# A change to a kernel

A Trainium2 kernel in Tile for eight cores. Each change is traced through the code before it is run; then its result is given, and at the end why.

## The inputs

From the reference program:

~~~python
D_MODEL = 1024
BATCH = 1
SEQ = 256
DEPTH = 1
CHUNK = 64
N_ATTN_HEADS = 8
HEAD_DIM = 64
D_ATTN = N_ATTN_HEADS * HEAD_DIM
LEFT_CHUNKS = 8
BAND = (LEFT_CHUNKS + 1) * CHUNK
REL_MAX = 128
REL_MIN = -(CHUNK - 1)
N_REL = REL_MAX - REL_MIN + 1
D_CONV = D_MODEL - D_ATTN
CONV_WIDTH = 31
D_MIX = D_ATTN + D_CONV
D_IN_COLS = 3 * D_ATTN + 2 * D_CONV
N_EXPERTS = 32
TOP_K = 4
D_EXPERT = D_MODEL
SWIGLU_ALPHA = 1.702
SWIGLU_LIMIT = 7.0
RMS_EPS = 1e-5
LN_EPS = 1e-5
kernel_name = "hymba_conformer_chunkattn_moe_block"
_drawn_inputs = setup_float32
def setup_float32(seed: int = 0) -> dict:
    key = jax.random.key(0)
    ks = jax.random.split(key, 20)
    f32 = jnp.float32
    L = DEPTH
    def nrm(k, shape, scale):
        return scale * jax.random.normal(k, shape, f32)
    return {
        "x": nrm(ks[0], (BATCH, SEQ, D_MODEL), 1.0),
        "norm_mix_g": 1.0 + nrm(ks[1], (L, D_MODEL), 0.02),
        "w_in": nrm(ks[2], (L, D_MODEL, D_IN_COLS), D_MODEL ** -0.5),
        "conv_dw_w": nrm(ks[3], (L, CONV_WIDTH, D_CONV), CONV_WIDTH ** -0.5),
        "conv_dw_b": nrm(ks[4], (L, D_CONV), 0.02),
        "conv_ln_g": 1.0 + nrm(ks[5], (L, D_CONV), 0.02),
        "conv_ln_b": nrm(ks[6], (L, D_CONV), 0.02),
        "rel_bias": nrm(ks[7], (L, N_ATTN_HEADS, N_REL), 0.1),
        "w_out": nrm(ks[8], (L, D_MIX, D_MODEL), D_MIX ** -0.5),
        "norm_ffn_g": 1.0 + nrm(ks[9], (L, D_MODEL), 0.02),
        "router_w": nrm(ks[10], (L, D_MODEL, N_EXPERTS), D_MODEL ** -0.5),
        "router_b": nrm(ks[11], (L, N_EXPERTS), 0.01),
        "exp_w_gate": nrm(ks[12], (L, N_EXPERTS, D_MODEL, D_EXPERT), D_MODEL ** -0.5),
        "exp_b_gate": nrm(ks[13], (L, N_EXPERTS, D_EXPERT), 0.02),
        "exp_w_up": nrm(ks[14], (L, N_EXPERTS, D_MODEL, D_EXPERT), D_MODEL ** -0.5),
        "exp_b_up": nrm(ks[15], (L, N_EXPERTS, D_EXPERT), 0.02),
        "exp_w_down": nrm(ks[16], (L, N_EXPERTS, D_EXPERT, D_MODEL), D_EXPERT ** -0.5),
        "exp_b_down": nrm(ks[17], (L, N_EXPERTS, D_MODEL), 0.02),
        "norm_final_g": 1.0 + nrm(ks[18], (D_MODEL,), 0.02),
    }
def setup_float32(seed=0):
    import zlib
    import numpy as np
    out = dict(_drawn_inputs(seed))
    spreads = {}
    factors = {'exp_b_gate': 6.565, 'exp_b_up': 8.0, 'exp_b_down': 6.317, 'norm_final_g': 2.904}
    for name, (base, spread) in spreads.items():
        noise = np.random.default_rng([zlib.crc32(name.encode()), seed]).standard_normal(out[name].shape)
        drawn = base * np.exp(spread * noise) if base else spread * noise
        out[name] = __import__('jax').numpy.asarray(drawn.astype(out[name].dtype))
    for name, factor in factors.items():
        out[name] = (out[name] * factor).astype(out[name].dtype)
    return out
def setup_inputs():
    return {k: jnp.asarray(v).astype(jnp.bfloat16) for k, v in setup_float32(0).items()}
~~~

## The kernel

This version passes the check below. Parts that the changes do not touch are left out, as marked.

~~~python
import concourse.bass as bass
import concourse.tile as tile
from concourse import mybir
ACT = mybir.ActivationFunctionType
OP = mybir.AluOpType
AX = mybir.AxisListType
BF = mybir.dt.bfloat16
F32 = mybir.dt.float32
F16 = mybir.dt.float16
GROUPS = [list(range(8))]
ALL = ("core_a", "core_b", "hbm")
CAP = 64
NE = 4
LIM = 7.0
def input_shard_spec():
    return {
        "w_in": (None, None, ALL),
        "conv_dw_w": (None, None, ALL),
        "conv_dw_b": (None, ALL),
        "conv_ln_g": (None, ALL),
        "conv_ln_b": (None, ALL),
        "rel_bias": (None, ALL, None),
        "exp_w_gate": (None, ALL, None, None),
        "exp_b_gate": (None, ALL, None),
        "exp_w_up": (None, ALL, None, None),
        "exp_b_up": (None, ALL, None),
        "exp_w_down": (None, ALL, None, None),
        "exp_b_down": (None, ALL, None),
    }
def kernel(tc: tile.TileContext, ins: dict, outs: list) -> None:
    nc = tc.nc
    out = outs[0]
    pe, dve, act, pool, sp = nc.tensor, nc.vector, nc.scalar, nc.gpsimd, nc.sync
    from contextlib import ExitStack
    with ExitStack() as stack:
        cst = stack.enter_context(tc.sbuf_pool(name="cst", bufs=1))
        wrk = stack.enter_context(tc.sbuf_pool(name="wrk", bufs=1))
        c4 = stack.enter_context(tc.sbuf_pool(name="c4", bufs=5))
        wp = stack.enter_context(tc.sbuf_pool(name="wp", bufs=8))
        ps = stack.enter_context(tc.psum_pool(name="ps", bufs=1))
        dr = stack.enter_context(tc.tile_pool(name="dr", bufs=1, space=bass.MemoryType.DRAM))
        def bank(k, dt=F32, name=None):
            return ps.tile([128, 512 if dt == F32 else 1024], dt, tag=f"b{k}", name=name or f"bank{k}")
        def big(name, dt=BF):
            return c4.tile([128, 2112], dt, tag="c4", name=name)
        seq = tc.keep_in_program_order
        neghalf = cst.tile([128, 2], F32, name="neghalf")
        dve.memset(neghalf[:], -0.5)
        warm = cst.tile([128, 1], F32, name="warm")
# ... lines 50 to 52 left out
        for t in range(2):
            sp.dma_start(out=xt[:, t, :], in_=ins["x"][0, t * 128:(t + 1) * 128, :])
        onesb = cst.tile([128, 128], BF, name="onesb")
        dve.memset(onesb[:], 1.0)
        pid = nc.partition_id()
        w_in = ins["w_in"][0].rearrange("(k p) c -> p k c", p=128)
        wi = wrk.tile([128, 8, 320], BF, tag="p5", name="wi")
        for i in range(4):
            sp.dma_start(out=wi[:, 2 * i:2 * i + 2, :], in_=w_in[:, 2 * i:2 * i + 2, :])
        wo = wrk.tile([128, 1024], BF, tag="p2d", name="wo")
        gm = wrk.tile([8, 128], BF, name="gm")
        cw = wrk.tile([32, 2, 64], BF, name="cw")
        Ed = dr.tile([1, 512], BF, name="Ed")
        Bm = wrk.tile([128, 256], BF, tag="Bm", name="Bm")
        rb_ = ins["rel_bias"][0, 0:1, :]
        def toeplitz(src, off, rows, cols):
            return bass.AP(src.tensor, src.offset + off, [[1, rows], [1, cols]])
        row = wrk.tile([1, 2432], BF, tag="row", name="row")
        R_FG, R_NG, R_LG, R_LB, R_RB, R_CB = 0, 1024, 2048, 2112, 2176, 2208
        ident = cst.tile([128, 128], BF, name="ident")
        identh = cst.tile([128, 128], F16, name="identh")
        identf = cst.tile([128, 128], F32, name="identf")
        pool.affine_select(out=identh[:], in_=onesb[:], compare_op=OP.is_equal, fill=0.0, base=0, pattern=[[-1, 128]], channel_multiplier=1)
        eps = cst.tile([128, 1], F32, name="eps")
        dve.memset(eps[:], 1e-5)
        dve.memset(cw[:], 0.0)
        pool.dma_start(out=gm[:], in_=ins["norm_mix_g"][0:1, :].rearrange("o (k p) -> (o k) p", p=128))
        pool.dma_start(out=cw[0:31, 0, :], in_=ins["conv_dw_w"][0])
        pool.dma_start(out=cw[1:32, 1, :], in_=ins["conv_dw_w"][0])
        dve.tensor_copy(out=ident[:], in_=identh[:])
        bg = wrk.tile([128, 128], BF, name="bg")
        bu = wrk.tile([128, 128], BF, name="bu")
        dve.memset(bg[:], 0.0)
        dve.memset(bu[:], 0.0)
        flip = cst.tile([128, 128], BF, name="flip")
        pool.affine_select(out=flip[:], in_=onesb[:], compare_op=OP.is_equal, fill=0.0, base=-127, pattern=[[1, 128]], channel_multiplier=1)
        bdn = wrk.tile([NE, 1024], BF, tag="p2e", name="bdn")
        hc = wrk.tile([128, 288], F16, name="hc")
        dve.memset(hc[:, 0:32], 0.0)
        def late_loads():
            yield lambda: sp.dma_start(out=Ed[0:1, 64:256], in_=ins["rel_bias"][0, 0:1, :])
            yield lambda: sp.dma_start(out=Ed[0:1, 0:64], in_=ins["rel_bias"][0, 0:1, 0:64])
            yield lambda: sp.dma_start(out=Ed[0:1, 256:384].unsqueeze(2), in_=ins["rel_bias"][0, 0:1, 191:192].unsqueeze(1).to_broadcast([1, 128, 1]))
            yield lambda: sp.dma_start(out=wo[0:64, :], in_=ins["w_out"][0, bass.ds(pid * 64, 64), :])
            yield lambda: sp.dma_start(out=row[0:1, R_CB:R_CB + 64], in_=ins["conv_dw_b"][0:1, :])
            yield lambda: sp.dma_start(out=Bm[:], in_=toeplitz(Ed[0:1, 0:384], 0, 128, 256))
            yield lambda: sp.dma_start(out=row[0:1, R_LG:R_LG + 64], in_=ins["conv_ln_g"][0:1, :])
            yield lambda: sp.dma_start(out=row[0:1, R_LB:R_LB + 64], in_=ins["conv_ln_b"][0:1, :])
            yield lambda: sp.dma_start(out=wo[64:128, :], in_=ins["w_out"][0, bass.ds(pid * 64 + 512, 64), :])
            yield lambda: sp.dma_start(out=bdn[:], in_=ins["exp_b_down"][0])
            yield lambda: sp.dma_start(out=bg[0:32, :], in_=ins["exp_b_gate"][0].rearrange("e (f p) -> (e f) p", p=128))
            yield lambda: sp.dma_start(out=bu[0:32, :], in_=ins["exp_b_up"][0].rearrange("e (f p) -> (e f) p", p=128))
        W = {}
        stream = []
        late = late_loads()
        def load_w(kind, e):
            t = wp.tile([128, 8, 1024], BF, tag="w", name=f"w_{kind}{e}")
            src = ins[{"g": "exp_w_gate", "u": "exp_w_up", "d": "exp_w_down"}[kind]][0, e]
            src = src.rearrange("(k p) f -> p k f", p=128)
            if (kind, e) == ("d", 3):
                cuts = [(slice(0, 8), slice(i * 256, (i + 1) * 256)) for i in range(3)]
                cuts += [(slice(a, b), slice(768, 1024)) for a, b in ((0, 4), (4, 6), (6, 8))]
            else:
                cuts = [(slice(i, i + 1), slice(0, 1024)) for i in range(8)]
            for ks, fs in cuts:
                d = sp.dma_start(out=t[:, ks, fs], in_=src[:, ks, fs])
                back = 4
                if len(stream) >= back:
                    tc.add_manual_dep(d.ins, stream[-back].ins.name, mybir.DependencyInfo(mybir.DependencyClass.Sync, mybir.DependencyReason.DATA), reason="pace the stream")
                stream.append(d)
                nxt = next(late, None)
                if nxt:
                    nxt()
            W[kind, e] = t
        ORDER = [(kind, e) for e in range(NE) for kind in "gu"] + [("d", e) for e in range(NE)]
        for kind, e in ORDER:
            load_w(kind, e)
        def heat(k, n):
            pj = bank(k, name="heat")
            for _ in range(n):
                seq(pe.matmul(pj[:, 0:512], lhsT=onesb[:], rhs=onesb[:].unsqueeze(1).to_broadcast([128, 4, 128]), start=True, stop=True))
        heat(7, 13)
        ss = wrk.tile([128, 4], F32, name="ss")
        junk = wrk.tile([128, 1024], BF, tag="p2a", name="junk")
        junk2 = wrk.tile([128, 1024], BF, tag="p2b", name="junk2")
# ... lines 138 to 141 left out
        ms = wrk.tile([128, 2], F32, name="ms")
        dve.tensor_tensor(out=ms[:], in0=ss[:, 0:2], in1=ss[:, 2:4], op=OP.add)
        dve.tensor_scalar(out=ms[:], in0=ms[:], scalar1=1.0 / 1024, scalar2=1e-5, op0=OP.mult, op1=OP.add)
        rs = wrk.tile([128, 2], F32, name="rs")
        seq(pool.tensor_tensor(out=rs[:], in0=ms[:], in1=neghalf[:], op=OP.pow))
        xs_ = big("xs", F16)
        xs = xs_[:, 0:2048].rearrange("p (t f) -> p t f", t=2)
        for h in range(2):
            for t in range(2):
                sl = slice(h * 512, (h + 1) * 512)
                seq(dve.tensor_scalar(out=xs[:, t, sl], in0=xt[:, t, sl], scalar1=rs[:, t:t + 1], scalar2=None, op0=OP.mult))
        seq(dve.tensor_copy(out=identf[:], in_=identh[:]))
        rwb = wrk.tile([128, 4, 64], BF, name="rwb")
        seq(pool.dma_start(out=row[0:1, R_FG:R_FG + 1024], in_=ins["norm_ffn_g"][0:1, :]))
        seq(pool.dma_start(out=row[0:1, R_NG:R_NG + 1024], in_=ins["norm_final_g"].rearrange("(o f) -> o f", o=1)))
        seq(pool.dma_start(out=row[0:1, R_RB:R_RB + 32], in_=ins["router_b"][0:1, :]))
        seq(pool.dma_start(out=rwb[:], in_=ins["router_w"][0].rearrange("(j m h) e -> m j (h e)", j=4, h=2)))
        utri = cst.tile([128, 128], BF, name="utri")
        pool.affine_select(out=utri[:], in_=onesb[:], compare_op=OP.is_gt, fill=0.0, base=0, pattern=[[1, 128]], channel_multiplier=-1)
        iotac = cst.tile([128, CAP], F32, name="iotac")
        pool.iota(iotac[:], pattern=[[1, CAP]], base=1, channel_multiplier=0, allow_small_or_imprecise_dtypes=True)
        pg = bank(6, BF)
        pe.transpose(pg[:, 0:8], gm[:], ident[0:8, 0:8])
        gT = wrk.tile([128, 8], F32, name="gT")
        act.copy(out=gT[:], in_=pg[:, 0:8])
        pw = bank(5, BF)
        pe.transpose(pw[:, 0:32], cw[:].rearrange("k s c -> k (s c)"), ident[0:32, 0:32])
        cwT = wrk.tile([128, 32], BF, name="cwT")
        act.mul(out=cwT[:], in_=pw[:, 0:32], mul=0.5)
        snd = big("snd", F16)
        pool.memset(snd[0:64, 0:2048], 0.0)
        hT = big("hT", F16)[:, 0:2048].rearrange("p (k n) -> p k n", k=8)
        for k in range(8):
# ... lines 175 to 182 left out
        for i, (c0, n) in enumerate(((0, 128), (128, 128), (256, 64))):
# ... lines 184 to 198 left out
        with tc.collective(replica_groups=GROUPS, shared_outs=[rcv[0:64, 0:2048]], sems=1, stream="sp") as cc:
# ... lines 200 to 202 left out
        id64 = wrk.tile([128, 64], BF, name="id64")
        with nc.allow_low_precision(reason="0/1 entries"):
            seq(dve.tensor_reduce(out=id64[:], in_=ident[:].rearrange("p (s c) -> p c s", s=2), axis=AX.X, op=OP.add))
        D = wrk.tile([128, 16, 64], BF, tag="p2c", name="D")
        seq(dve.tensor_tensor(out=D[:], in0=id64[:].unsqueeze(1).to_broadcast([128, 16, 64]),
                              in1=cwT[:].rearrange("p (u s) -> p u s", s=2)[:, :, 0:1].to_broadcast([128, 16, 64]), op=OP.mult))
        sel16 = wrk.tile([128, 16], BF, name="sel16")
        selT = wrk.tile([128, 2, 32], BF, name="selT")
        G32 = wrk.tile([128, 32], F32, name="G32")
        G = cst.tile([128, 4, 32], F32, name="G")
# ... lines 213 to 215 left out
        selown = wrk.tile([128, 2, 32], BF, name="selown")
# ... lines 217 to 221 left out
        seq(dve.tensor_reduce(out=G32[:], in_=identf[:].rearrange("p (j i) -> p i j", i=32), axis=AX.X, op=OP.add))
        pool.tensor_copy(out=G[:], in_=G32[:].unsqueeze(1).to_broadcast([128, 4, 32]))
        s32 = wrk.tile([32, 4], F32, name="s32")
        seq(dve.tensor_reduce(out=s32[:], in_=identf[0:32, 0:32].rearrange("p (r k) -> p k r", k=4), axis=AX.X, op=OP.add))
        seq(dve.tensor_scalar(out=s32[:], in0=s32[:], scalar1=1.0 / 512, scalar2=None, op0=OP.mult))
        selCB = wrk.tile([128, 2, 32], BF, name="selCB")
        with nc.allow_low_precision(reason="0/1 entries"):
            seq(dve.tensor_reduce(out=selCB[:], in_=ident[:].rearrange("p (s c i) -> p c i s", s=2, c=2), axis=AX.X, op=OP.add))
        def strip(i, lo=0, n=256):
            return rcv[0:64, bass.ds((pid + 8 * i) // 5 * 256 + lo, n)]
        pb = bank(0)
        for lo, n, src in ((0, 64, R_CB), (64, 64, R_LG), (128, 64, R_LB), (192, 32, R_RB)):
            pe.matmul(pb[:, lo:lo + n], lhsT=onesb[0:1, :], rhs=row[0:1, src:src + n], start=True, stop=True)
        qT = wrk.tile([64, 256], F16, tag="qT", name="qT")
        kT = wrk.tile([64, 256], F16, tag="kT", name="kT")
        seq(act.mul(out=qT[:], in_=strip(0), mul=0.125))
        seq(dve.tensor_copy(out=kT[:], in_=strip(1)))
        th = wrk.tile([64, 256], F32, tag="k1a", name="th")
        seq(act.activation(out=th[:], in_=strip(4), func=ACT.Tanh, scale=0.5))
        dve.scalar_tensor_tensor(out=hc[0:64, 30:286], in0=th[:], scalar=1.0, in1=strip(3), op0=OP.add, op1=OP.mult)
        dve.scalar_tensor_tensor(out=hc[64:128, 31:287], in0=th[:], scalar=1.0, in1=strip(3), op0=OP.add, op1=OP.mult)
        v = wrk.tile([128, 2, 64], F16, name="v")
# ... lines 244 to 253 left out
        nmx = wrk.tile([128, 2], F32, name="nmx")
        sm = wrk.tile([128, 2], F32, name="sm")
        P = wrk.tile([128, 384], F16, name="P")
        rsm = wrk.tile([128, 2], F32, name="rsm")
# ... lines 258 to 265 left out
        cbb = wrk.tile([128, 224], F32, name="cbb")
        act.copy(out=cbb[:, 0:64], in_=pb[:, 0:64])
        act.mul(out=cbb[:, 64:192], in_=pb[:, 64:192], mul=0.5)
        act.copy(out=cbb[:, 192:224], in_=pb[:, 192:224])
        def bc2(ap):
            return ap.unsqueeze(1).to_broadcast([128, 2, 64])
        cv = wrk.tile([128, 2, 64], F32, tag="cv", name="cv")
        dve.tensor_tensor(out=cv[:], in0=pcv[:, 0:128].rearrange("p (t c) -> p t c", t=2), in1=bc2(cbb[:, 0:64]), op=OP.add)
        cs = wrk.tile([128, 4], F32, name="cs")
        cq = wrk.tile([128, 2, 64], F32, tag="cq", name="cq")
        seq(dve.tensor_reduce(out=cs[:, 0:2], in_=cv[:], axis=AX.X, op=OP.add))
        seq(dve.tensor_tensor(out=cq[:], in0=cv[:], in1=cv[:], op=OP.mult))
        seq(dve.tensor_reduce(out=cs[:, 2:4], in_=cq[:], axis=AX.X, op=OP.add))
        pst = bank(6)
        seq(pe.transpose(pst[0:4, 0:128], cs[:], identf[:]))
        st = wrk.tile([4, 128], F32, name="st")
        seq(dve.tensor_copy(out=st[:], in_=pst[0:4, 0:128]))
        sta = wrk.tile([32, 128], F32, name="sta")
# ... lines 284 to 286 left out
        mix = wrk.tile([128, 2, 128], F16, name="mix")
# ... lines 288 to 290 left out
        PT = wrk.tile([128, 384], F16, name="PT")
        seq(dve.tensor_copy(out=PT[:], in_=ppt[:, 0:384]))
        seq(dve.reciprocal(out=rsm[:], in_=sm[:]))
# ... lines 294 to 299 left out
        gb = wrk.tile([128, 2, 64], F32, tag="gb", name="gb")
# ... lines 301 to 304 left out
        nmu = wrk.tile([128, 2], F32, name="nmu")
        dve.tensor_scalar(out=nmu[:], in0=pst2[:, 0:2], scalar1=-1.0, scalar2=None, op0=OP.mult)
        var = wrk.tile([128, 2], F32, name="var")
        seq(dve.tensor_tensor(out=var[:], in0=pst2[:, 0:2], in1=nmu[:], op=OP.mult))
        seq(dve.tensor_tensor(out=var[:], in0=var[:], in1=pst2[:, 2:4], op=OP.add))
        seq(dve.tensor_scalar(out=var[:], in0=var[:], scalar1=0.0, scalar2=1e-5, op0=OP.max, op1=OP.add))
        lrs = wrk.tile([128, 2], F32, name="lrs")
        seq(pool.tensor_tensor(out=lrs[:], in0=var[:], in1=neghalf[:], op=OP.pow))
        z = wrk.tile([128, 2, 64], F32, name="z")
# ... lines 314 to 317 left out
        zt = wrk.tile([128, 2, 64], F32, tag="zt", name="zt")
# ... lines 319 to 325 left out
        gL = wrk.tile([128, 2, 256], F32, name="gL")
        act.copy(out=gL[:].rearrange("p i c -> p (i c)"), in_=pgl[:])
# ... lines 328 to 335 left out
        mixT = wrk.tile([128, 256], F16, name="mixT")
        act.copy(out=mixT[:], in_=pmt[:, 0:256])
# ... lines 338 to 347 left out
        rw = wrk.tile([128, 4, 2, 32], F32, tag="rw", name="rw")
# ... lines 349 to 353 left out
        tL = wrk.tile([128, 256], F32, tag="k1b", name="tL")
# ... lines 355 to 358 left out
        sq = wrk.tile([128, 256], F32, tag="sq", name="sq")
        s1x = wrk.tile([128, 1], F32, name="s1x")
        act.activation(out=sq[:], in_=px2[:, 0:256], func=ACT.Square, accum_out=s1x[:])
        tT = wrk.tile([128, 2, 4, 32], F32, tag="k1c", name="tT")
# ... lines 363 to 368 left out
        s2x = wrk.tile([128, 1], F32, name="s2x")
        dve.tensor_scalar(out=s2x[:], in0=psb[:, 0:1], scalar1=1.0 / 1024, scalar2=1e-5, op0=OP.mult, op1=OP.add)
        r2 = wrk.tile([128, 1], F32, name="r2")
        seq(pool.tensor_tensor(out=r2[:], in0=s2x[:], in1=neghalf[:, 0:1], op=OP.pow))
        lg = wrk.tile([32, 32], F32, name="lg")
        dve.scalar_tensor_tensor(out=lg[:], in0=plg[0:32, 0:32], scalar=r2[0:32, :], in1=cbb[0:32, 192:224], op0=OP.mult, op1=OP.add)
        call = wrk.tile([128, 2, 32], F32, name="call")
# ... lines 376 to 379 left out
        town = wrk.tile([32, 1024], BF, name="town")
        for j in range(4):
            sl = slice(32 * j, 32 * j + 32)
            if j % 2:
                act.activation(out=town[:, j * 256:(j + 1) * 256], in_=tL[sl, :], func=ACT.Copy, scale=r2[sl, :])
            else:
                dve.tensor_scalar(out=town[:, j * 256:(j + 1) * 256], in0=tL[sl, :], scalar1=r2[sl, :], scalar2=None, op0=OP.mult)
        tall = big("tall")[:, 0:2048].rearrange("p (t f) -> p t f", t=2)
# ... lines 388 to 391 left out
        xhi = wrk.tile([128, 256], BF, tag="qT", name="xhi")
        xhl = wrk.tile([128, 256], BF, tag="kT", name="xhl")
        act.copy(out=xhi[64:128, :], in_=px2[64:128, 0:256])
        act.copy(out=xhl[0:64, :], in_=xhi[64:128, :])
        dve.tensor_tensor(out=xhl[64:128, :], in0=px2[64:128, 0:256], in1=xhi[64:128, :], op=OP.subtract)
        gCB = [wrk.tile([32, 256], BF, tag=("gb", "zt")[i], name=f"gCB{i}") for i in range(2)]
        for i in range(2):
            act.copy(out=gCB[i][:], in_=gL[64 + 32 * i:96 + 32 * i, 1, :])
        heat(5, 6)
        mine = call[:, :, bass.ds(pid * NE, NE)]
        m8 = wrk.tile([128, 2, 8], F32, name="m8")
        mask = wrk.tile([128, 2, NE], BF, name="mask")
# ... lines 404 to 408 left out
        pe.matmul(ppos[:, 0:NE], lhsT=utri[:], rhs=mask[:, 0, :], start=True, stop=True)
        pe.matmul(ppos[:, NE:2 * NE], lhsT=utri[:], rhs=mask[:, 1, :], start=True, stop=False)
        pe.matmul(ppos[:, NE:2 * NE], lhsT=onesb[:], rhs=mask[:, 0, :], start=False, stop=True)
        for t in range(2):
            pe.matmul(ppos[0:1, 8:8 + NE], lhsT=onesb[:, 0:1], rhs=mask[:, t, :], start=(t == 0), stop=(t == 1))
        pos = wrk.tile([128, 2, NE], F32, name="pos")
        dve.scalar_tensor_tensor(out=pos[:], in0=ppos[:, 0:2 * NE].rearrange("p (t e) -> p t e", t=2), scalar=1.0, in1=mask[:], op0=OP.add, op1=OP.mult)
        cnt = wrk.tile([1, 8], mybir.dt.int32, name="cnt")
        act.copy(out=cnt[:, 0:NE], in_=ppos[0:1, 8:8 + NE])
        dve.tensor_reduce(out=cnt[:, NE:NE + 1], in_=ppos[0:1, 8:8 + NE], axis=AX.X, op=OP.max)
        S = wrk.tile([128, 2, NE, CAP], BF, name="S")
        for t in range(2):
            dve.tensor_tensor(out=S[:, t], in0=iotac[:].unsqueeze(1).to_broadcast([128, NE, CAP]),
                              in1=pos[:, t, :].unsqueeze(2).to_broadcast([128, NE, CAP]), op=OP.is_equal)
        nm = wrk.tile([128, 2], F32, name="nm")
        es = wrk.tile([128, 2], F32, name="es")
        ex4 = wrk.tile([128, 2, 4], F32, name="ex4")
        ex = wrk.tile([128, 2, NE], F32, name="ex")
        comb = wrk.tile([128, 2, NE], F32, name="comb")
        combh = wrk.tile([128, 2, NE], BF, name="combh")
# ... lines 429 to 437 left out
        for t in range(2):
            pe.transpose(pcb[0:NE, t * 128:(t + 1) * 128], combh[:, t, :], ident[:])
        cbT = wrk.tile([NE, 256], BF, name="cbT")
        act.mul(out=cbT[:], in_=pcb[0:NE, 0:256], mul=2.0)
        Sw = wrk.tile([128, 2, NE, 2, CAP], BF, tag="p2d", name="Sw")
        for t in range(2):
            for d in range(2):
                pool.tensor_tensor(out=Sw[:, t, :, d, :], in0=S[:, t], in1=combh[:, t, :].unsqueeze(2).to_broadcast([128, NE, CAP]), op=OP.mult)
        xe = big("xe")[:, 0:2048].rearrange("p (k n) -> p k n", k=8)
        for kk in range(4):
            pgt = bank(kk)
            for k2 in range(2):
                k = 2 * kk + k2
                for t in range(2):
                    pe.matmul(pgt[:, k2 * 256:(k2 + 1) * 256], lhsT=tall[:, t, k * 128:(k + 1) * 128],
                              rhs=S[:, t].rearrange("p e c -> p (e c)"), start=(t == 0), stop=(t == 1))
            (act.copy if kk % 2 else dve.tensor_copy)(out=xe[:, 2 * kk:2 * kk + 2, :].rearrange("p k n -> p (k n)"), in_=pgt[:])
        ohot = wrk.tile([128, 32, CAP], BF, tag="p5", name="ohot")
        pool.tensor_copy(out=ohot[:], in_=ident[:, 0:32].unsqueeze(2).to_broadcast([128, 32, CAP]))
        SwT = wrk.tile([128, NE, 256], BF, name="SwT")
        def build_swt(e):
            pw_ = bank(6, BF)
            for t in range(2):
                pe.transpose(pw_[:, t * 128:(t + 1) * 128], Sw[:, t, e].rearrange("p d c -> p (d c)"), ident[:])
            act.copy(out=SwT[:, e, :], in_=pw_[:, 0:256])
        hid = {}
        accA = accC = accB = None
        def gate_up(e):
            pgu = []
            for kind, brows, bk in (("g", bg, 4), ("u", bu, 5)):
                p = bank(bk, name=f"p{kind}")
                w = W[kind, e]
                for f in range(8):
                    o = p[:, f * CAP:(f + 1) * CAP]
                    pe.matmul(o, lhsT=brows[:], rhs=ohot[:, e * 8 + f, :], start=True, stop=False)
                    for k in range(8):
                        pe.matmul(o, lhsT=w[:, k, f * 128:(f + 1) * 128], rhs=xe[:, k, e * CAP:(e + 1) * CAP],
                                  start=False, stop=(k == 7))
                pgu.append(p)
            g = wrk.tile([128, 512], F32, tag="p2a", name="g")
            dve.tensor_scalar(out=g[:], in0=pgu[0][:], scalar1=LIM, scalar2=None, op0=OP.min)
            t_ = wrk.tile([128, 512], F32, tag="p2b", name="t")
            act.activation(out=t_[:], in_=g[:], func=ACT.Tanh, scale=0.851)
            u = wrk.tile([128, 512], F32, tag="p2c", name="u")
            dve.tensor_scalar(out=u[:], in0=pgu[1][:], scalar1=LIM, scalar2=-LIM, op0=OP.min, op1=OP.max)
            dve.scalar_tensor_tensor(out=u[:], in0=u[:], scalar=1.0, in1=g[:], op0=OP.add, op1=OP.mult)
            h = wrk.tile([128, 8, CAP], BF, tag=f"hid{e}", name="hid")
            dve.scalar_tensor_tensor(out=h[:].rearrange("p f c -> p (f c)"), in0=t_[:], scalar=1.0, in1=u[:], op0=OP.add, op1=OP.mult)
            hid[e] = h
            if e == NE - 1:
                act.activation(out=warm[:], in_=t_[:, 0:1], func=ACT.Sqrt, scale=0.0, bias=eps[:])
        def down(e):
            py = bank(5 if e % 2 == 0 else 4, name="py")
            w = W["d", e]
            for k in range(8):
                for h in range(2):
                    pe.matmul(py[64 * h:64 * h + 64, :], lhsT=hid[e][:, k, :], rhs=w[:, k, h * 512:(h + 1) * 512],
                              start=(k == 0), stop=(k == 7), tile_position=(0, 64 * h), skip_group_check=True)
                if 8 * e + k >= 16:
                    for h in range(1):
                        seq(pe.matmul(px2[:, 256:512], lhsT=onesb[:], rhs=w[:, k, h * 512:h * 512 + 256], start=False, stop=True, skip_group_check=True))
            y = wrk.tile([128, 512], BF, tag=f"y{e % 2}", name="y")
            dve.tensor_copy(out=y[:, 0:256], in_=py[:, 0:256])
            act.copy(out=y[:, 256:512], in_=py[:, 256:512])
            return y
        def combine(e, y):
            for t in range(2):
                ts = slice(t * 128, (t + 1) * 128)
                seq(pe.matmul(accA[t][:], lhsT=SwT[0:64, e, ts], rhs=y[0:64, :], start=False, stop=False, skip_group_check=True))
                pe.matmul(accC[:, t * 256:(t + 1) * 256], lhsT=SwT[64:128, e, ts], rhs=y[64:128, 0:256], start=False, stop=False, skip_group_check=True)
                pe.matmul(accB[t][:, 0:256], lhsT=SwT[64:128, e, ts], rhs=y[64:128, 256:512], start=False, stop=False, skip_group_check=True)
        parts = [big("partA")[:, 0:1024].rearrange("p (t f) -> p t f", t=2),
                 wrk.tile([128, 2, 256], BF, tag="rw", name="partC")[:], wrk.tile([128, 2, 256], BF, name="partB")[:]]
        yz = [wrk.tile([128, 256], BF, name=f"yz{i}") for i in range(2)]
        for i in range(2):
            pool.memset(yz[i][:], 0.0)
        hidS = wrk.tile([128, 2, 256], BF, name="hidS")
        def scatter_hidden():
            e = NE - 1
            ph = bank(5, BF)
            for k in range(2):
                pe.transpose(ph[0:64, k * 128:(k + 1) * 128], hid[e][:, 6 + k, :], ident[:])
            hT3 = wrk.tile([64, 256], BF, tag="k1a", name="hT3")
            dve.tensor_copy(out=hT3[:], in_=ph[0:64, 0:256])
            pq = bank(5)
            for k in range(2):
                pe.matmul(pq[:, k * 256:(k + 1) * 256], lhsT=hT3[:, k * 128:(k + 1) * 128], rhs=SwT[0:64, e, :], start=True, stop=True)
            dve.tensor_copy(out=hidS[:].rearrange("p k n -> p (k n)"), in_=pq[:])
        def down_q(q, k0=0, k1=8):
            e = NE - 1
            w = W["d", e]
            if k0 == 0:
                pyq[:] = [bank(b, name="pyq") for b in ((0, 1) if q == 3 else (5, 4))]
            for k in range(k0, k1):
                for h in range(2):
                    c0 = q * 256 + h * 128
                    mm = pe.matmul(pyq[h][64 * h:64 * h + 64, 0:128], lhsT=hid[e][:, k, :], rhs=w[:, k, c0:c0 + 128],
                                   start=(k == 0), stop=(k == (5 if q == 3 else 7)), tile_position=(0, 64 * h), skip_group_check=True)
                    if k == k0:
                        seq(mm)
        def evac_q(q):
            y = yz[q % 2]
            seq(dve.tensor_copy(out=y[0:64, 0:128], in_=pyq[0][0:64, 0:128]))
            seq(act.copy(out=y[64:128, 128:256], in_=pyq[1][64:128, 0:128]))
        pyq = []
        def direct():
            for k in range(2):
                for t in range(2):
                    seq(pe.matmul(accB[t][:, 0:256], lhsT=hidS[:, k, t * 128:(t + 1) * 128], rhs=W["d", NE - 1][:, 6 + k, 768:1024],
                                  start=False, stop=True, skip_group_check=True))
        def acc_of(q, t):
            return accA[t][:, q * 256:(q + 1) * 256] if q < 2 else accC[:, t * 256:(t + 1) * 256] if q == 2 else accB[t][:, 0:256]
        def combine_q(q):
            for t in range(2):
                seq(pe.matmul(acc_of(q, t), lhsT=SwT[:, NE - 1, t * 128:(t + 1) * 128], rhs=yz[q % 2][:], start=False, stop=True, skip_group_check=True))
        REST = 256 - CAP
        blocks = [(b, min(128, REST - b)) for b in range(0, REST, 128)]
        def overflow():
            iox = wrk.tile([128, REST], F32, tag="k1a", name="iox")
            pool.iota(iox[:], pattern=[[1, REST]], base=CAP + 1, channel_multiplier=0, allow_small_or_imprecise_dtypes=True)
            wx = {kind: wp.tile([128, 8, 1024], BF, tag="w", name=f"wx_{kind}") for kind in "gud"}
            S2 = wrk.tile([128, 2, REST], BF, tag="k1b", name="S2")
            S2T = wrk.tile([128, len(blocks), 256], BF, tag="k1c", name="S2T")
            xe2 = big("xe2")[:, 0:8 * REST].rearrange("p (k n) -> p k n", k=8)
            h2 = wrk.tile([128, 8, REST], BF, tag="row", name="h2")
            y2 = wrk.tile([128, len(blocks), 1024], BF, tag="p5", name="y2")
            g = wrk.tile([128, REST], F32, tag="p2b", name="g2")
            t_ = wrk.tile([128, REST], F32, tag="p2c", name="t2")
            u = wrk.tile([128, REST], F32, tag="p2d", name="u2")
            for e in range(NE):
                mycnt = nc.values_load(cnt[0:1, e:e + 1], engines=engines, min_val=0, max_val=256)
                with tc.If(mycnt > CAP):
                    for kind, name in (("g", "exp_w_gate"), ("u", "exp_w_up"), ("d", "exp_w_down")):
                        pool.dma_start(out=wx[kind][:], in_=ins[name][0, e].rearrange("(k p) f -> p k f", p=128))
                    for t in range(2):
                        dve.tensor_scalar(out=S2[:, t, :], in0=iox[:], scalar1=pos[:, t, e:e + 1], scalar2=None, op0=OP.is_equal)
                    for k in range(8):
                        px = bank(5)
                        for t in range(2):
                            pe.matmul(px[:, 0:REST], lhsT=tall[:, t, k * 128:(k + 1) * 128], rhs=S2[:, t, :], start=(t == 0), stop=(t == 1))
                        dve.tensor_copy(out=xe2[:, k, :], in_=px[:, 0:REST])
                    for t in range(2):
                        dve.tensor_scalar(out=S2[:, t, :], in0=S2[:, t, :], scalar1=comb[:, t, e:e + 1], scalar2=0.5, op0=OP.mult, op1=OP.mult)
                    for i, (b0, n) in enumerate(blocks):
                        pw_ = bank(5, BF)
                        for t in range(2):
                            pe.transpose(pw_[0:n, t * 128:(t + 1) * 128], S2[:, t, b0:b0 + n], ident[:])
                        act.copy(out=S2T[0:n, i, :], in_=pw_[0:n, 0:256])
                    for f in range(8):
                        pgu = []
                        for kind, brows, bk in (("g", bg, 4), ("u", bu, 5)):
                            p = bank(bk)
                            pe.matmul(p[:, 0:REST], lhsT=brows[:], rhs=ident[:, e * 8 + f:e * 8 + f + 1].to_broadcast([128, REST]), start=True, stop=False)
                            for k in range(8):
                                pe.matmul(p[:, 0:REST], lhsT=wx[kind][:, k, f * 128:(f + 1) * 128], rhs=xe2[:, k, :], start=False, stop=(k == 7))
                            pgu.append(p)
                        dve.tensor_scalar(out=g[:], in0=pgu[0][:, 0:REST], scalar1=LIM, scalar2=None, op0=OP.min)
                        act.activation(out=t_[:], in_=g[:], func=ACT.Tanh, scale=0.851)
                        dve.tensor_scalar(out=u[:], in0=pgu[1][:, 0:REST], scalar1=LIM, scalar2=-LIM, op0=OP.min, op1=OP.max)
                        dve.scalar_tensor_tensor(out=u[:], in0=u[:], scalar=1.0, in1=g[:], op0=OP.add, op1=OP.mult)
                        dve.scalar_tensor_tensor(out=h2[:, f, :], in0=t_[:], scalar=1.0, in1=u[:], op0=OP.add, op1=OP.mult)
                    for i, (b0, n) in enumerate(blocks):
                        for h in range(2):
                            py = bank(4)
                            for k in range(8):
                                pe.matmul(py[0:n, :], lhsT=h2[:, k, b0:b0 + n], rhs=wx["d"][:, k, h * 512:(h + 1) * 512], start=(k == 0), stop=(k == 7))
                            act.copy(out=y2[0:n, i, h * 512:(h + 1) * 512], in_=py[0:n, :])
                        for t in range(2):
                            sel = S2T[0:n, i, t * 128:(t + 1) * 128]
                            for o, c0, m in ((accA[t][:], 0, 512), (accC[:, t * 256:(t + 1) * 256], 512, 256), (accB[t][:, 0:256], 768, 256)):
                                pe.matmul(o, lhsT=sel, rhs=y2[0:n, i, c0:c0 + m], start=False, stop=False, skip_group_check=True)
            act.activation(out=warm[:], in_=eps[:], func=ACT.Sqrt)
        for e in range(NE):
            build_swt(e)
        for e in range(NE):
            gate_up(e)
        accA = [bank(0, name="accA0"), bank(1, name="accA1")]
        accC = bank(2, name="accC")
        accB = [bank(3, name="accB0"), bank(6, name="accB1")]
        for t in range(2):
            cl = cbT[:, t * 128:(t + 1) * 128]
            for o, c0, n, first in ((accA[t][:], 0, 512, True), (accC[:, t * 256:(t + 1) * 256], 512, 256, t == 0), (accB[t][:, 0:256], 768, 256, True)):
                seq(pe.matmul(o, lhsT=cl, rhs=bdn[:, c0:c0 + n], start=first, stop=False, skip_group_check=True))
        engines = [mybir.EngineType.PE, mybir.EngineType.DVE, mybir.EngineType.Activation, mybir.EngineType.Pool]
        fullest = nc.values_load(cnt[0:1, NE:NE + 1], engines=engines, min_val=0, max_val=256)
        with tc.If(fullest > CAP):
            overflow()
        y = down(0)
        scatter_hidden()
        for e in range(1, NE - 1):
            y2 = down(e)
            combine(e - 1, y)
            y = y2
        down_q(0)
# ... lines 632 to 637 left out
        for t in range(2):
            seq((act.copy if t else dve.tensor_copy)(out=parts[0][:, t, :], in_=accA[t][:]))
        down_q(2)
        evac_q(2)
# ... lines 642 to 644 left out
        evac_q(3)
        seq(act.copy(out=parts[1].rearrange("p t f -> p (t f)"), in_=accC[:]))
        direct()
        combine_q(3)
        for t in range(2):
            seq((act.copy if t else dve.tensor_copy)(out=parts[2][:, t, :], in_=accB[t][:, 0:256]))
        triggers = []
        def in_turn(tr):
            if triggers:
                tc.add_manual_dep(tr.ins, triggers[-1].ins.name, mybir.DependencyInfo(mybir.DependencyClass.NoSync, mybir.DependencyReason.DATA), reason="exchanges in turn")
            triggers.append(tr)
        recvs = [big("recvA")[:, 0:1024].rearrange("p (t f) -> p t f", t=2),
                 wrk.tile([128, 2, 256], BF, tag="k1b", name="recvC")[:], wrk.tile([128, 2, 256], BF, tag="k1c", name="recvB")[:]]
        ev = big("every")[:, 0:2048].rearrange("p (t f) -> p t f", t=2)
        rse = wrk.tile([128, 2, 1], F32, name="rse")
        s1 = wrk.tile([64, 3], F32, name="s1")
        sq3 = wrk.tile([64, 256], F32, tag="sq", name="sq3")
        x3g = [wrk.tile([64, 256], BF, tag="Bm", name="x3A"), wrk.tile([32, 256], BF, tag="cv", name="x3C"), wrk.tile([32, 256], BF, tag="cq", name="x3B")]
        def reduce_scatter(n):
            with tc.collective(replica_groups=GROUPS, shared_outs=[recvs[n]], sems=1, stream=f"rs{n}") as cc:
                inc = cc.remote_dma_broadcast_einops(recvs[n], parts[n], remote_sem=cc.sems[0], rearrange="R (S a) t f -> S (R a) t f")
                in_turn(cc.last_trigger)
                cc.wait_inc(cc.sems[0], inc, acquire=[recvs[n]])
        def add_up(pt, n):
            for t in range(2):
                for j in range(2 if n == 0 else 1):
                    seq(pe.matmul(pt[32 * j:32 * j + 32, 0:256], lhsT=selT[:, t, :], rhs=recvs[n][:, t, j * 256:(j + 1) * 256],
                                  start=False, stop=(t == 1), tile_position=(0, 32 * j), skip_group_check=True))
        def gather(n):
            j0, nj = ((0, 2), (2, 1), (3, 1))[n]
            evh = ev[:, :, j0 * 256:(j0 + nj) * 256]
            with tc.collective(replica_groups=GROUPS, shared_outs=[evh], sems=1, stream=f"ag{n}") as cc:
                inc = 0
                for j in range(nj):
                    inc += cc.remote_dma_broadcast_einops(ev[:, :, (j0 + j) * 256:(j0 + j + 1) * 256], x3g[n][32 * j:32 * j + 32, :], remote_sem=cc.sems[0],
                                                          repeat="R (t a) f -> S (R a) t f", sizes={"t": 2})
                    in_turn(cc.last_trigger)
                cc.wait_inc(cc.sems[0], inc, acquire=[evh])
        pss = bank(1, name="pss")
        ms3 = wrk.tile([32, 2], F32, name="ms3")
        std = wrk.tile([32, 1], F32, name="std")
        rst = wrk.tile([32, 1], F32, name="rst")
# ... lines 687 to 689 left out
        seq(dve.tensor_tensor(out=x3g[0][:], in0=px2[0:64, 0:256], in1=gL[0:64, 1, :], op=OP.mult))
        seq(act.activation(out=sq3[:], in_=px2[0:64, 0:256], func=ACT.Square, accum_out=s1[:, 0:1]))
        gather(0)
        pxC, pxB = bank(5, name="pxC"), bank(4, name="pxB")
        for i, p in enumerate((pxC, pxB)):
            seq(pe.matmul(p[0:32, 0:256], lhsT=selCB[:, i, :], rhs=xhl[:], start=True, stop=False, skip_group_check=True))
        pxB2 = bank(0, name="pxB2")
        seq(pe.matmul(pxB2[0:32, 0:256], lhsT=selCB[:, 1, :], rhs=xhl[:], start=True, stop=False, skip_group_check=True))
        add_up(pxC, 1)
        seq(act.activation(out=sq3[0:32, :], in_=pxC[0:32, 0:256], func=ACT.Square, accum_out=s1[0:32, 1:2]))
        seq(pe.matmul(pss[0:32, 0:1], lhsT=G[0:64, 0, :], rhs=s1[:, 0:1], start=True, stop=True))
        seq(dve.tensor_scalar(out=ms3[:, 0:1], in0=pss[0:32, 0:1], scalar1=1.0 / 1024, scalar2=1e-5, op0=OP.mult, op1=OP.add))
        seq(dve.scalar_tensor_tensor(out=ms3[:, 1:2], in0=s1[0:32, 1:2], scalar=1.0 / 1024, in1=ms3[:, 0:1], op0=OP.mult, op1=OP.add))
        seq(dve.tensor_tensor(out=x3g[1][:], in0=pxC[0:32, 0:256], in1=gCB[0][:], op=OP.mult))
# ... lines 704 to 706 left out
        seq(act.activation(out=sq3[0:32, :], in_=pxB[0:32, 0:256], func=ACT.Square, accum_out=s1[0:32, 2:3]))
        seq(dve.tensor_tensor(out=x3g[2][:], in0=pxB2[0:32, 0:256], in1=gCB[1][:], op=OP.mult))
        gather(2)
        seq(act.activation(out=std[:], in_=s1[0:32, 2:3], func=ACT.Sqrt, scale=1.0 / 1024, bias=ms3[:, 1:2]))
        seq(dve.reciprocal(out=rst[:], in_=std[:]))
# ... lines 712 to 715 left out
        fin = [wrk.tile([128, 1024], BF, tag=f"p2{chr(97 + t)}", name=f"fin{t}") for t in range(2)]
# ... lines 717 to 722 left out
~~~

## The check

Each version is built for the chip and then run in the instruction-level simulator with its race detector on. The run must end, and the outputs must be finite and agree with the reference within bounds. A version can fail by a data race, a semaphore race, a deadlock, NaN or inf, wrong values, a read of memory that it has not written, or a refusal by the build. The simulator fills memory that was never written with NaN and refuses most reads of bytes that still belong to an earlier tile. Tile gives a tile its slot at its first write; tiles of one tag take their slots in the order in which the code first writes them, while other ready work may be reordered; a deadlock over slots is found when the kernel is built.

## Change 1, to the kernel above

~~~diff
--- before.py
+++ after.py
@@ -80,13 +80,9 @@
         pool.dma_start(out=cw[0:31, 0, :], in_=ins["conv_dw_w"][0])
         pool.dma_start(out=cw[1:32, 1, :], in_=ins["conv_dw_w"][0])
         dve.tensor_copy(out=ident[:], in_=identh[:])
-        bg = wrk.tile([128, 128], BF, name="bg")
-        bu = wrk.tile([128, 128], BF, name="bu")
-        dve.memset(bg[:], 0.0)
-        dve.memset(bu[:], 0.0)
         flip = cst.tile([128, 128], BF, name="flip")
         pool.affine_select(out=flip[:], in_=onesb[:], compare_op=OP.is_equal, fill=0.0, base=-127, pattern=[[1, 128]], channel_multiplier=1)
-        bdn = wrk.tile([NE, 1024], BF, tag="p2e", name="bdn")
+        ball = wrk.tile([3 * NE, 1024], BF, tag="p2e", name="ball")
         hc = wrk.tile([128, 288], F16, name="hc")
         dve.memset(hc[:, 0:32], 0.0)
         def late_loads():
@@ -99,9 +95,9 @@
             yield lambda: sp.dma_start(out=row[0:1, R_LG:R_LG + 64], in_=ins["conv_ln_g"][0:1, :])
             yield lambda: sp.dma_start(out=row[0:1, R_LB:R_LB + 64], in_=ins["conv_ln_b"][0:1, :])
             yield lambda: sp.dma_start(out=wo[64:128, :], in_=ins["w_out"][0, bass.ds(pid * 64 + 512, 64), :])
-            yield lambda: sp.dma_start(out=bdn[:], in_=ins["exp_b_down"][0])
-            yield lambda: sp.dma_start(out=bg[0:32, :], in_=ins["exp_b_gate"][0].rearrange("e (f p) -> (e f) p", p=128))
-            yield lambda: sp.dma_start(out=bu[0:32, :], in_=ins["exp_b_up"][0].rearrange("e (f p) -> (e f) p", p=128))
+            yield lambda: sp.dma_start(out=ball[0:NE, :], in_=ins["exp_b_down"][0])
+            yield lambda: sp.dma_start(out=ball[NE:2 * NE, :], in_=ins["exp_b_gate"][0])
+            yield lambda: sp.dma_start(out=ball[2 * NE:3 * NE, :], in_=ins["exp_b_up"][0])
         W = {}
         stream = []
         late = late_loads()
@@ -452,27 +448,29 @@
                     pe.matmul(pgt[:, k2 * 256:(k2 + 1) * 256], lhsT=tall[:, t, k * 128:(k + 1) * 128],
                               rhs=S[:, t].rearrange("p e c -> p (e c)"), start=(t == 0), stop=(t == 1))
             (act.copy if kk % 2 else dve.tensor_copy)(out=xe[:, 2 * kk:2 * kk + 2, :].rearrange("p k n -> p (k n)"), in_=pgt[:])
-        ohot = wrk.tile([128, 32, CAP], BF, tag="p5", name="ohot")
-        pool.tensor_copy(out=ohot[:], in_=ident[:, 0:32].unsqueeze(2).to_broadcast([128, 32, CAP]))
         SwT = wrk.tile([128, NE, 256], BF, name="SwT")
         def build_swt(e):
             pw_ = bank(6, BF)
             for t in range(2):
                 pe.transpose(pw_[:, t * 128:(t + 1) * 128], Sw[:, t, e].rearrange("p d c -> p (d c)"), ident[:])
             act.copy(out=SwT[:, e, :], in_=pw_[:, 0:256])
-        hid = {}
+        hid, hn = {}, {}
         accA = accC = accB = None
         def gate_up(e):
             pgu = []
-            for kind, brows, bk in (("g", bg, 4), ("u", bu, 5)):
-                p = bank(bk, name=f"p{kind}")
+            for i, kind in enumerate("gu"):
+                p = bank((0, 4)[e % 2] + i, name=f"p{kind}")
                 w = W[kind, e]
-                for f in range(8):
-                    o = p[:, f * CAP:(f + 1) * CAP]
-                    pe.matmul(o, lhsT=brows[:], rhs=ohot[:, e * 8 + f, :], start=True, stop=False)
-                    for k in range(8):
-                        pe.matmul(o, lhsT=w[:, k, f * 128:(f + 1) * 128], rhs=xe[:, k, e * CAP:(e + 1) * CAP],
-                                  start=False, stop=(k == 7))
+                r = NE * (i + 1) + e
+                for k in range(-1, 8):
+                    for h in range(2):
+                        fs = slice(h * 512, (h + 1) * 512)
+                        if k < 0:
+                            lhsT, rhs = ident[0:3 * NE, r:r + 1].to_broadcast([3 * NE, CAP]), ball[:, fs]
+                        else:
+                            lhsT, rhs = xe[:, k, e * CAP:(e + 1) * CAP], w[:, k, fs]
+                        pe.matmul(p[64 * h:64 * h + 64, :], lhsT=lhsT, rhs=rhs, start=(k < 0), stop=(k == 7),
+                                  tile_position=(0, 64 * h), skip_group_check=True)
                 pgu.append(p)
             g = wrk.tile([128, 512], F32, tag="p2a", name="g")
             dve.tensor_scalar(out=g[:], in0=pgu[0][:], scalar1=LIM, scalar2=None, op0=OP.min)
@@ -481,11 +479,18 @@
             u = wrk.tile([128, 512], F32, tag="p2c", name="u")
             dve.tensor_scalar(out=u[:], in0=pgu[1][:], scalar1=LIM, scalar2=-LIM, op0=OP.min, op1=OP.max)
             dve.scalar_tensor_tensor(out=u[:], in0=u[:], scalar=1.0, in1=g[:], op0=OP.add, op1=OP.mult)
-            h = wrk.tile([128, 8, CAP], BF, tag=f"hid{e}", name="hid")
-            dve.scalar_tensor_tensor(out=h[:].rearrange("p f c -> p (f c)"), in0=t_[:], scalar=1.0, in1=u[:], op0=OP.add, op1=OP.mult)
-            hid[e] = h
+            h = wrk.tile([128, 512], BF, tag=f"hn{e % 2}", name="hn")
+            dve.scalar_tensor_tensor(out=h[:], in0=t_[:], scalar=1.0, in1=u[:], op0=OP.add, op1=OP.mult)
+            hn[e] = h
             if e == NE - 1:
                 act.activation(out=warm[:], in_=t_[:, 0:1], func=ACT.Sqrt, scale=0.0, bias=eps[:])
+        def turn(e):
+            ph = bank(6 if e < NE - 1 else 5, BF)
+            for q in range(4):
+                pe.transpose(ph[:, q * 128:(q + 1) * 128], hn[e][:, q * 128:(q + 1) * 128], ident[:])
+            hd = wrk.tile([128, 2, 4, CAP], BF, tag=f"hid{e}", name="hid")
+            act.copy(out=hd[:].rearrange("p h q c -> p q h c"), in_=ph[:, 0:512].rearrange("p (q h c) -> p q h c", q=4, h=2))
+            hid[e] = hd[:].rearrange("p h q c -> p (h q) c")
         def down(e):
             py = bank(5 if e % 2 == 0 else 4, name="py")
             w = W["d", e]
@@ -514,14 +519,9 @@
         hidS = wrk.tile([128, 2, 256], BF, name="hidS")
         def scatter_hidden():
             e = NE - 1
-            ph = bank(5, BF)
-            for k in range(2):
-                pe.transpose(ph[0:64, k * 128:(k + 1) * 128], hid[e][:, 6 + k, :], ident[:])
-            hT3 = wrk.tile([64, 256], BF, tag="k1a", name="hT3")
-            dve.tensor_copy(out=hT3[:], in_=ph[0:64, 0:256])
             pq = bank(5)
             for k in range(2):
-                pe.matmul(pq[:, k * 256:(k + 1) * 256], lhsT=hT3[:, k * 128:(k + 1) * 128], rhs=SwT[0:64, e, :], start=True, stop=True)
+                pe.matmul(pq[:, k * 256:(k + 1) * 256], lhsT=hn[e][64:128, 256 + k * 128:384 + k * 128], rhs=SwT[64:128, e, :], start=True, stop=True)
             dve.tensor_copy(out=hidS[:].rearrange("p k n -> p (k n)"), in_=pq[:])
         def down_q(q, k0=0, k1=8):
             e = NE - 1
@@ -585,9 +585,9 @@
                         act.copy(out=S2T[0:n, i, :], in_=pw_[0:n, 0:256])
                     for f in range(8):
                         pgu = []
-                        for kind, brows, bk in (("g", bg, 4), ("u", bu, 5)):
+                        for kind, r, bk in (("g", NE + e, 4), ("u", 2 * NE + e, 5)):
                             p = bank(bk)
-                            pe.matmul(p[:, 0:REST], lhsT=brows[:], rhs=ident[:, e * 8 + f:e * 8 + f + 1].to_broadcast([128, REST]), start=True, stop=False)
+                            pe.matmul(p[:, 0:REST], lhsT=ball[:, f * 128:(f + 1) * 128], rhs=ident[0:3 * NE, r:r + 1].to_broadcast([3 * NE, REST]), start=True, stop=False)
                             for k in range(8):
                                 pe.matmul(p[:, 0:REST], lhsT=wx[kind][:, k, f * 128:(f + 1) * 128], rhs=xe2[:, k, :], start=False, stop=(k == 7))
                             pgu.append(p)
@@ -611,17 +611,20 @@
             build_swt(e)
         for e in range(NE):
             gate_up(e)
+            if e:
+                turn(e - 1)
         accA = [bank(0, name="accA0"), bank(1, name="accA1")]
         accC = bank(2, name="accC")
         accB = [bank(3, name="accB0"), bank(6, name="accB1")]
         for t in range(2):
             cl = cbT[:, t * 128:(t + 1) * 128]
             for o, c0, n, first in ((accA[t][:], 0, 512, True), (accC[:, t * 256:(t + 1) * 256], 512, 256, t == 0), (accB[t][:, 0:256], 768, 256, True)):
-                seq(pe.matmul(o, lhsT=cl, rhs=bdn[:, c0:c0 + n], start=first, stop=False, skip_group_check=True))
+                seq(pe.matmul(o, lhsT=cl, rhs=ball[0:NE, c0:c0 + n], start=first, stop=False, skip_group_check=True))
         engines = [mybir.EngineType.PE, mybir.EngineType.DVE, mybir.EngineType.Activation, mybir.EngineType.Pool]
         fullest = nc.values_load(cnt[0:1, NE:NE + 1], engines=engines, min_val=0, max_val=256)
         with tc.If(fullest > CAP):
             overflow()
+        turn(NE - 1)
         y = down(0)
         scatter_hidden()
         for e in range(1, NE - 1):
~~~

### Trace

1. The hunks in order.
 - Setup: `bg`, `bu` and their two memsets go. `bdn` (tag p2e, [4,1024]) becomes `ball` [12,1024].
 - `late_loads`: three DMAs now write `ball` rows 0:4, 4:8 and 8:12.
 - `ohot` (tag p5) goes.
 - `gate_up`: banks 0,1 for even e and 4,5 for odd e. Tokens become stationary, weights moving, with column tiles at 0 and 64. The result is `hn[e]`, [128,512] BF, tags hn0/hn1.
 - New `turn(e)`: four transposes into bank 6 (bank 5 for e=3), then a copy to `hid{e}`.
 - `scatter_hidden`: reads `hn[3][64:128]` and `SwT[64:128]`; `hT3` goes.
 - `overflow`: bias from `ball`.
 - Main sequence: `turn(e - 1)` after each `gate_up(e)` with e>0, bias from `ball[0:NE, ...]`, and `turn(NE - 1)` after the If.

2. Are all bytes of `ball` written before the first read? Each core's shard has 4 experts, so `ins["exp_b_gate"][0]` is [4,1024] and fills rows 4..7. `exp_b_up` fills rows 8..11 and `exp_b_down` rows 0..3. All 12 rows by 1024 columns are covered, so a contraction over 12 partitions multiplies no unwritten NaN by zero. A DMA may start at partition 4 or 8. The generator still yields 12 loads, one per stream DMA, and there are more than 12 stream DMAs.

3. Bias selection. `r = NE * (i + 1) + e`: for gate e=0, r=4; for gate e=3, r=7; for up e=0, r=8; for up e=3, r=11. `ident[0:12, r:r+1].to_broadcast([12, 64])` is one in row r for all 64 slots. The product is [64,512], holding ball[r, fs] in every slot. The step-0 stationary operand is an ordinary access pattern with its partitions in dim 0. Both operands start at partition 0 and are bf16.

4. The loop in `gate_up`. k=-1, h=0 writes p[0:64, 0:512] with start, and h=1 writes p[64:128] with start. k=0..7 accumulate xe[:, k, 64e:64e+64] (K=128, M=64) against w[:, k, 512h:512h+512]. Does the start of h=1 clear the bits of h=0? The Trainium skill's PSUM page says that a clear covers the bank times the quadrants written. h=0 holds quadrants 0,1 and h=1 holds 2,3, so the two groups are independent. 512 fp32 fill one bank exactly. Column tiles at 0 and 64 match the output partitions. The K=12 bias matmul also starts at row 0, and the later K=128 matmuls include those rows, so there are no disjoint row tiles sharing the bank. PSUM writes land in issue order.

5. Is all of p written before DVE reads p[:]? Yes: both halves, all 512 columns. Element p[64h+c, j] is feature 512h+j of slot c. The activation arithmetic is elementwise and unchanged, and `hn` is written whole.

6. Layout of `turn`. Transpose q puts hn[:, 128q:128q+128] into ph[:, 128q..], so ph[j', q, h, c] is feature 512h+128q+j' of slot c. The copy writes hd[p, h, q, c] through a "p q h c" view whose free steps are 64, 256, 1. Flattening (h q) gives k=4h+q, and 128k+j' = 512h+128q+j'. For h=1, q=2, k=6, which is features 768..895. That is the order `down` and `down_q` need. The output dtype bf16 equals the input dtype. Each transpose writes an even, unit-step run of 128 columns, and the copy reads columns 0:512, all written.

7. Slots of hn. Order: gate_up(0), gate_up(1), turn(0), gate_up(2), turn(1), gate_up(3), turn(2), If, turn(3). hn[2] takes slot hn0 after turn(0) has read hn[0]. hn[3] takes hn1 after turn(1) has read hn[1]. Both readers come earlier in the code and need nothing from the later tile, so no cycle forms. hn[3] then lives through turn(3) and `scatter_hidden`; nothing later takes hn1.

8. Banks.
 - Banks 0,1: the xe gathers `pgt` are copied out to `xe`, which gate_up(0) needs anyway. gate_up(2) reuses the banks after DVE has read experts' 0 values, and accA0/accA1 follow after DVE has read expert 2.
 - Bank 6: build_swt(3), turn(0), turn(1), turn(2), then accB1. Each earlier tile ends with an Activation copy that precedes the next first write.
 - Bank 5: gate_up(3) up, overflow's tiles, turn(3), down(0), pq, down(2).
 - Is px2 hit? It is live throughout while `pgt` in the passing code takes banks 0..3, `build_swt` takes 6 and `gate_up` takes 4 and 5. Only bank 7 remains for it, and no changed line touches bank 7.

9. Could the program-ordered bias matmuls into accB1 stall? They wait for the copy of turn(2), which waits for hn[2] from gate_up(2). Neither depends on an accumulator, so the chain moves. turn(3) after the If needs bank 5 and hn[3], both available.

10. `scatter_hidden`. The old stationary was slots by features 768..1023. The new one is hn[3][64:128, 256+128k : 384+128k], that is h=1, j=256..511, features 768..1023, slots 0..63. The rhs `SwT[64:128, e, :]` is the d=1 copy. Sw is written for d in 0,1 from the same S and combh, so it equals the 0:64 copy. Both operands start at partition 64, with K=64. The old bf16 values are the same numbers. The second start in bank 5 clears bits only, after the k=0 single-matmul group is complete.

11. `overflow`. lhsT ball[:, 128f:128f+128] is [12,128], rhs is [12,192], and rows r=4+e and 8+e are right. p5 now passes from wi straight to y2, and wi's reads are long finished. k1a passes from th to iox. Any remaining reader of bg, bu, bdn, ohot or hT3 in the printed code? None is left.

12. Space, per partition, rounded to 32 B. wp is 8*16384=131072. c4 is 5*4224=21120. cst is 2656. The printed wrk tags come to 55296 before the change. xt and rcv are allocated in left-out lines; the five c4 slots would suit xt, xs, snd, hT, rcv. The sum before is 210144; the change adds 2048 (hn0, hn1) and drops 512 (bg, bu), giving 211680. Against 212992 (the approximate 208 KiB) 1312 remain. The printed tags fit, but narrowly, and a left-out tile could upset it.

13. Correction to the wording of step 8: in banks 0,1 what gate_up(2) awaits is DVE's read of expert 0's gate and up sums. The conclusion stands.

14. Weighing. Layout, bias rows, slot reuse and bank reuse all close. The riskiest new access is `scatter_hidden` reading hn[3] and SwT at partitions 64:128, closed by the `(h c)` layout and by the loop that fills Sw for both d. What stays open is the narrow space margin and the builder's acceptance of a step-0 stationary operand; no printed line turns either into a fault. The forecast is a pass.

Verdict before the run: it passes the check (chance of passing: 85 in 100).

### Result

The version passed the check.

## Why change 1 passed

A near version deadlocked:

~~~text
concourse.bass_interp.DeadlockException: Deadlock detected!
Tile bank6_2259 (needed by I-2260, InstMatmult from kernel.py::490) is waiting for a slot of tag 'b6' of pool 'ps' (bufs=1); all of that tag's slots are held by accB1_972.
If the tiles on a line above must be live at the same time, raise bufs= for their tag or give some of them another tag.
Core 0, ins I-2261, InstMatmult from kernel.py::490 deadlocked waiting for instruction I-2260, InstMatmult from kernel.py::490 to start in instruction I-2261
Core 0, ins I-2262, InstMatmult from kernel.py::490 deadlocked waiting for instruction I-2260, InstMatmult from kernel.py::490 to start in instruction I-2262
[cut]
~~~

From that version to this one:

~~~diff
--- before.py
+++ after.py
@@ -460,5 +460,5 @@
             pgu = []
             for i, kind in enumerate("gu"):
-                p = bank((4, 0)[e % 2] + i, name=f"p{kind}")
+                p = bank((0, 4)[e % 2] + i, name=f"p{kind}")
                 w = W[kind, e]
                 r = NE * (i + 1) + e
@@ -486,5 +486,5 @@
                 act.activation(out=warm[:], in_=t_[:, 0:1], func=ACT.Sqrt, scale=0.0, bias=eps[:])
         def turn(e):
-            ph = bank(6, BF)
+            ph = bank(6 if e < NE - 1 else 5, BF)
             for q in range(4):
                 pe.transpose(ph[:, q * 128:(q + 1) * 128], hn[e][:, q * 128:(q + 1) * 128], ident[:])
~~~

The place most likely to break is the fourth expert's `turn(NE - 1)`. The main sequence writes the bias into `accB = [bank(3, name="accB0"), bank(6, name="accB1")]` first, and calls `turn(NE - 1)` only after the `If`. accB1 then stays live until it is copied into `parts[2]` at the end. Tag `b6` has one slot (`bufs=1`).

In the near version `turn` always used `bank(6, BF)`. The message says that tile bank6 needs a slot of `b6` and that accB1 holds it. The waiting instructions shown all stand on line 490, which by the second hunk's header is the `pe.transpose` of `turn`; since `turn(0)` to `turn(2)` come before accB1's first write, the call is `turn(3)`. accB1 is released only after the last combine for expert 3, which needs `hid[3]`, which that same transpose must produce. That is a cycle. The rule, a slot passes on only after its holder's last use, comes from the message and the language of tags.

Here `ph = bank(6 if e < NE - 1 else 5, BF)` sends that one transpose to bank 5. The pairing `(0, 4)[e % 2] + i` puts experts 1 and 3 on banks 4 and 5, read into `g` and `u` before the transpose. It also puts expert 2's last use of banks 0 and 1 ahead of accA. `turn(0)` to `turn(2)` use bank 6 before accB1's first write.

The trace in hindsight. The forecast was right. Step 8 decided it: it lists bank 6 as build_swt(3), turn(0) to turn(2), then accB1, and gives turn(3) bank 5; step 9 adds that turn(3) finds bank 5 available. Step 9 does not spell out that turn(3) on bank 6 would wait on accB1 for ever.

Step 8's words "after DVE has read experts' 0 values" were set right in step 13. The bank 7 claim for px2 was an inference about left-out lines, drawn from the banks that the printed code takes, and step 12's placement of xt and rcv was a guess. The pass settles that the space fits and that the builder accepts the step-0 stationary operand. The simulator does not settle the chip's view of either.

To carry over. When a step is moved past the first write of a long-lived accumulator in a one-slot PSUM tag, check that its scratch bank is not that accumulator's tag, above all if the accumulator's last use needs the step's result.
